# A change to a kernel

A Trainium2 kernel in Tile. Each change is traced through the code before it is run; then its result is given, and at the end why.

## The inputs

From the reference program:

~~~python
D_MODEL = 1024
BATCH = 1
SEQ = 512
DEPTH = 1
CHUNK = 64
D_MIX = D_MODEL
D_LRU = D_MIX // 2
D_SGU = D_MIX - D_LRU
LRU_HEADS = 8
LRU_HEAD_DIM = D_LRU // LRU_HEADS
CONV_WIDTH = 4
LRU_C = 8.0
SGU_HEADS = 8
SGU_HEAD_DIM = D_SGU // SGU_HEADS
SGU_BLOCK = 128
N_GROUPS = 4
EXPERTS_PER_GROUP = 8
N_EXPERTS = N_GROUPS * EXPERTS_PER_GROUP
TOP_K = 2
D_EXPERT = D_MODEL // 2
MOE_BLOCK = 512
EPS = 1e-6
kernel_name = "hybrid_rglru_gmlp_hmoe_block"
_drawn_inputs = setup_inputs
def setup_inputs(seed: int = 0) -> dict:
    key = jax.random.key(seed)
    ks = jax.random.split(key, 32)
    f32 = jnp.float32
    L = DEPTH
    nrm = lambda k, shape, scale: jax.random.normal(k, shape, f32) * scale
    gain = lambda k, shape: 1.0 + 0.01 * jax.random.normal(k, shape, f32)
    base = jax.random.uniform(ks[10], (L, D_LRU), f32, 0.9, 0.999) ** (1.0 / LRU_C)
    lru_lambda = jnp.log(base) - jnp.log1p(-base)
    return {
        "x": nrm(ks[0], (BATCH, SEQ, D_MODEL), 1.0),
        "c": nrm(ks[1], (BATCH, D_MODEL), 1.0),
        "ada_w": nrm(ks[2], (L, D_MODEL, 6 * D_MODEL), D_MODEL ** -0.5),
        "ada_b": nrm(ks[3], (L, 6 * D_MODEL), 0.01),
        "norm1_g": gain(ks[4], (L, D_MODEL)),
        "w_in": nrm(ks[5], (L, D_MODEL, 2 * D_MIX), D_MODEL ** -0.5),
        "conv_w": nrm(ks[6], (L, CONV_WIDTH, D_LRU), CONV_WIDTH ** -0.5),
        "conv_b": nrm(ks[7], (L, D_LRU), 0.01),
        "gate_a_w": nrm(ks[8], (L, LRU_HEADS, LRU_HEAD_DIM, LRU_HEAD_DIM), LRU_HEAD_DIM ** -0.5),
        "gate_a_b": nrm(ks[9], (L, D_LRU), 0.01),
        "gate_i_w": nrm(ks[11], (L, LRU_HEADS, LRU_HEAD_DIM, LRU_HEAD_DIM), LRU_HEAD_DIM ** -0.5),
        "gate_i_b": nrm(ks[12], (L, D_LRU), 0.01),
        "lru_lambda": lru_lambda,
        "sgu_ln_g": gain(ks[13], (L, D_SGU)),
        "sgu_ln_b": nrm(ks[14], (L, D_SGU), 0.01),
        "sgu_w": nrm(ks[15], (L, SGU_HEADS, SGU_BLOCK, SGU_BLOCK), SGU_BLOCK ** -0.5),
        "sgu_b": gain(ks[16], (L, SGU_HEADS, SGU_BLOCK)),
        "w_out": nrm(ks[17], (L, D_MIX, D_MODEL), D_MIX ** -0.5),
        "norm2_g": gain(ks[18], (L, D_MODEL)),
        "router_group_w": nrm(ks[19], (L, D_MODEL, N_GROUPS), D_MODEL ** -0.5),
        "router_group_b": nrm(ks[20], (L, N_GROUPS), 0.01),
        "router_expert_w": nrm(ks[21], (L, D_MODEL, N_EXPERTS), D_MODEL ** -0.5),
        "router_expert_b": nrm(ks[22], (L, N_EXPERTS), 0.01),
        "expert_w1": nrm(ks[23], (L, N_EXPERTS, D_MODEL, D_EXPERT), D_MODEL ** -0.5),
        "expert_w3": nrm(ks[24], (L, N_EXPERTS, D_MODEL, D_EXPERT), D_MODEL ** -0.5),
        "expert_w2": nrm(ks[25], (L, N_EXPERTS, D_EXPERT, D_MODEL), D_EXPERT ** -0.5),
        "final_g": gain(ks[26], (D_MODEL,)),
    }
def setup_inputs(seed=0):
    import zlib
    import numpy as np
    out = dict(_drawn_inputs(seed))
    spreads = {}
    factors = {'norm1_g': 12.86,
     'conv_b': 28.624,
     'gate_a_b': 64.0,
     'gate_i_b': 195.792,
     'sgu_ln_g': 200.0,
     'sgu_ln_b': 200.0,
     'sgu_b': 64.0,
     'norm2_g': 35.219,
     'router_group_b': 29.417,
     'router_expert_b': 118.173,
     'final_g': 164.374}
    for name, (base, spread) in spreads.items():
        noise = np.random.default_rng([zlib.crc32(name.encode()), seed]).standard_normal(out[name].shape)
        drawn = base * np.exp(spread * noise) if base else spread * noise
        out[name] = __import__('jax').numpy.asarray(drawn.astype(out[name].dtype))
    for name, factor in factors.items():
        out[name] = (out[name] * factor).astype(out[name].dtype)
    return out
~~~

## The kernel

This version passes the check below. Parts that the changes do not touch are left out, as marked.

~~~python
import numpy as np
import concourse.bass as bass
import concourse.tile as tile
from concourse import mybir
from concourse._compat import with_exitstack
from contextlib import ExitStack
F32 = mybir.dt.float32
F32R = mybir.dt.float32r
BF = mybir.dt.bfloat16
I32 = mybir.dt.int32
AF = mybir.ActivationFunctionType
OP = mybir.AluOpType
AX = mybir.AxisListType
P = 128
S, D, KD = 512, 1024, 8
NT = S // P
E, F, FC = 32, 512, 4
SLOT = 64
FIXED = 4
MID = 14
SMALL = E - FIXED - 2 - MID
CAP = ((FIXED, 64), (1, 96), (1, 32), (MID, 64), (SMALL, 32))
PAIRS = [(FIXED + 2 + i, 2) for i in range(0, MID, 2)]
QUADS = [(FIXED + 2 + MID + i, 4) for i in range(0, SMALL, 4)]
BLOCKS = [(0, 2), (2, 2), QUADS[0], PAIRS[0], (FIXED, 2), PAIRS[1], PAIRS[2], QUADS[1], *PAIRS[3:], QUADS[2]]
NB = len(BLOCKS)
OVER_AT = 11
FB, FA = 4, 3
F0 = 2
NOVER = 16
WP, WQ = 5, 2
RING = ["wp"] * WP + ["l8"] + ["wq"] * WQ + ["ft"] * 4
FIRST = ["wp"] * WP + ["wq"] * WQ + ["ft"] * 4 + ["l8"] * 3
WARM = 18
EPS = 1e-6
LAST = tuple((slice(c, c + 256), 4) for c in range(0, 1024, 256))
@with_exitstack
def trunk(ctx, tc, a, out):
    nc = tc.nc
    sync, act, pool, dve, pe = nc.sync, nc.scalar, nc.gpsimd, nc.vector, nc.tensor
    ctx.enter_context(tc.manual_schedule(engines={mybir.EngineType.SP}))
    const = ctx.enter_context(tc.tile_pool(name="const", bufs=1))
    wp = ctx.enter_context(tc.tile_pool(name="wp", bufs=WP))
    small = ctx.enter_context(tc.tile_pool(name="small", bufs=2))
    psum = ctx.enter_context(tc.tile_pool(name="psum", bufs=2, space=bass.MemoryType.PSUM))
    ft = ctx.enter_context(tc.tile_pool(name="ft", bufs=2))
    front = ctx.enter_context(ExitStack())
    fp = front.enter_context(tc.tile_pool(name="fp", bufs=1))
    mixer = ctx.enter_context(ExitStack())
    fa = mixer.enter_context(tc.tile_pool(name="fa", bufs=1, side="right"))
    ring = ["h", "y", "c"]
    turn = [0]
    def bank(tag=None, shape=(P, 512), dt=F32):
        if tag is None:
            tag = ring[turn[0] % 3]
            turn[0] += 1
        return psum.tile(list(shape), dt, name=tag)
    def wtile(shape):
        return wp.tile(list(shape), F32, name="w8")
    def w8r():
        return ft.tile([P, 2, 2, 512], F32R, name="w8r", bufs=4)
    def t4(shape):
        return ft.tile(list(shape), F32, name="w8r", bufs=4)
    def t2(shape):
        return ft.tile(list(shape), F32, name="t2", bufs=6)
    def l8(dt=F32):
        return const.tile([P, 4, S], dt, name="l8", bufs=5)
    def split(hi, lo, src):
        act.activation(hi, src, AF.Copy)
        dve.tensor_tensor(lo, src, hi.bitcast(F32), op=OP.subtract)
    def three(o, w, x, first, last):
        pe.matmul(o, w[0], x[0], start=first, stop=False)
        pe.matmul(o, w[1], x[0], start=False, stop=False)
        pe.matmul(o, w[0], x[1], start=False, stop=last)
    def paired(v):
        return v.rearrange("p (k c i) -> p k i c", c=P, i=2)
    def parity(v):
        return v.rearrange("p (m i) -> p i m", i=2)
    def rep(v, n):
        return v.rearrange("p (a o) -> p a o", o=1).to_broadcast([P, v.shape[1], n])
    off = {}
    rows = []
    def load_rows(q, tile_, items):
        n = 0
        for name, ap in items:
            ap = ap.rearrange("(k p) -> k p", p=P)
            k = ap.shape[0]
            q.dma_start(tile_[n:n + k], ap)
            off[name] = n
            n += k
        return n
    by_hand = ctx.enter_context(ExitStack())
    by_hand.enter_context(tc.manual_schedule())
    rows_a = fa.tile([P, P], F32, name="rows_a")
    rows_b = fa.tile([P, P], F32, name="rows_b")
    pool.memset(rows_a, 0.0)
    pool.memset(rows_b, 0.0)
    rows_c = fa.tile([KD, P], F32, name="rows_c")
    x2 = const.tile([P, NT, D], F32, name="x2")
# ... lines 100 to 104 left out
    jp = fa.tile([P, P], F32, name="jp")
    pool.iota(jp, pattern=[[1, P]], base=0, channel_multiplier=-1, allow_small_or_imprecise_dtypes=True)
    ident = const.tile([P, P], F32, name="ident")
    dve.tensor_scalar(ident, jp, 0.0, None, op0=OP.is_equal)
    identr = const.tile([P, P], F32R, name="identr")
    dve.tensor_copy(identr, ident)
    before = fp.tile([P, P], BF, name="before")
    dve.tensor_scalar(before, jp, 0.0, None, op0=OP.is_gt)
    ones = fp.tile([P, P], BF, name="ones")
    dve.memset(ones, 1.0)
    onesf = fa.tile([P, 64], F32, name="onesf")
    dve.memset(onesf, 1.0)
    pidx = fa.tile([P, P], F32, name="pidx")
    pool.iota(pidx, pattern=[[0, P]], base=0, channel_multiplier=1, allow_small_or_imprecise_dtypes=True)
    slot = const.tile([P, P], F32, name="slot")
    pool.iota(slot, pattern=[[1, P]], base=1, channel_multiplier=0, allow_small_or_imprecise_dtypes=True)
    eidx = fp.tile([P, 1, E], F32, name="eidx")
    pool.iota(eidx, pattern=[[0, 1], [1, E]], base=0, channel_multiplier=0, allow_small_or_imprecise_dtypes=True)
    gidx = fp.tile([P, 4, 8], F32, name="gidx")
    pool.iota(gidx, pattern=[[1, 4], [0, 8]], base=0, channel_multiplier=0, allow_small_or_imprecise_dtypes=True)
    ge = fa.tile([P, 5], F32, name="ge")
    for j in range(5):
        dve.tensor_scalar(ge[:, j:j + 1], pidx[:, :1], 32.0 * j, None, op0=OP.is_ge)
    of4 = const.tile([P, 2, 4], F32, name="of4")
    of2 = const.tile([P, 2, 2], F32, name="of2")
    of31 = const.tile([P, 2, 2], F32, name="of31")
# ... lines 131 to 134 left out
    cap = const.tile([P, E], F32, name="cap")
# ... lines 136 to 139 left out
    quad = fp.tile([P, P], F32, name="quad")
# ... lines 141 to 143 left out
    eps = const.tile([P, 1], F32, name="eps")
# ... lines 145 to 148 left out
    class Ada:
        def __init__(self, pieces):
            self.pieces = pieces
        def load(self):
# ... lines 153 to 156 left out
            for kk in range(2):
# ... lines 158 to 163 left out
                self.w.append(t)
        def mm(self, kk=None):
            if kk != 1:
                self.ps = bank("m")
            for k in range(KD) if kk is None else range(4 * kk, 4 * kk + 4):
                j = k % 4
                pe.matmul(self.ps[32 * j:32 * j + 32], cond[:, k:k + 1].to_broadcast([P, 32]), self.w[k // 4][:, j, :],
                          start=(k < 4), stop=(k >= 4), tile_position=(0, 32 * j))
            if kk != 0:
                self.m = t2((P, 512))
                act.activation(self.m, self.ps, AF.Copy)
        def columns(self, second):
            ps = bank("m", (P, 4))
            for q in range(4):
                m = paired(self.m)[:, q // 2, q % 2] if second else self.m[:, q * P:(q + 1) * P]
                pe.matmul(ps[:, q:q + 1], m, quad[:, 0:1], start=True, stop=True)
            return ps
        def row(self, t):
            ps = bank("m")
            pe.matmul(ps, quad, self.m, start=True, stop=True)
            dve.tensor_tensor(t, ps, t, op=OP.add)
    class Block:
        def __init__(self, src):
            self.src, self.raw, self.r = src, [], []
        def load(self, kk):
            raw = wtile((P, 4, 512))
            sync.dma_start(raw, self.src[:, 4 * kk:4 * kk + 4, :])
            self.raw.append(raw)
        def split(self, k):
            raw = self.raw[k // 4][:, k % 4]
            if k % 2 == 0:
                self.parts = w8r()
            hi, lo = self.parts[:, k % 2, 0], self.parts[:, k % 2, 1]
            act.activation(hi, raw, AF.Copy)
            self.r.append((hi, lo))
            return lambda: dve.tensor_tensor(lo, raw, hi.bitcast(F32), op=OP.subtract)
# ... lines 200 to 221 left out
    def spread(t, ap):
        sync.dma_start(t, bass.AP(tensor=ap.tensor, offset=ap.offset, ap=[[0, P], [1, t.shape[1]]]))
    sbb = fa.tile([P, 4, P], F32, name="sbb")
    src = a["sgu_b"][0].rearrange("(c h) i -> h c i", h=2)
# ... lines 226 to 229 left out
    for kk in range(2):
# ... lines 231 to 233 left out
    for name in ("gate_a_w", "gate_i_w"):
        t = fa.tile([P, 4, P], F32, name=name)
        pool.memset(t, 0.0)
        src = a[name][0].rearrange("(c h) d e -> h d c e", h=2)
# ... lines 238 to 240 left out
    g1b = fp.tile([P, D], F32, name="g1b")
# ... lines 242 to 250 left out
    wr = fp.tile([P, KD, 40], F32, name="wr")
# ... lines 252 to 255 left out
    rb = fp.tile([P, 40], F32, name="rb")
# ... lines 257 to 259 left out
    g2b = const.tile([P, D], F32, name="g2b")
# ... lines 261 to 266 left out
    for kk in range(2):
        b_o[1].load(kk)
    def rstd_of(ms):
        n = ms.shape[1]
        v = small.tile([P, n], F32, name=f"rs_v{n}")
        r = small.tile([P, n], F32, name=f"rs_r{n}")
        t = small.tile([P, n], F32, name=f"rs_t{n}")
# ... lines 274 to 281 left out
    cond = fp.tile([P, KD], F32, name="cond")
# ... lines 283 to 286 left out
    warm = fa.tile([P, 1], F32, name="warm")
    act.activation(warm, ident[:, 0:1], AF.Sqrt)
    def keep_warm(n):
        pt = bank("m", (P, P))
        for i in range(n):
            pe.matmul(pt, ident, ident, start=True, stop=True)
    keep_warm(WARM)
    cols_a = const.tile([P, 64], F32, name="cols_a")
    cols_b = fa.tile([P, P], F32, name="cols_b")
    cols_g = fp.tile([P, 24], F32, name="cols_g")
    def ca(name, k, n=1):
        return cols_a[:, off[name] + k:off[name] + k + n]
    def cg(name, k):
        return cols_g[:, off[name] + k:off[name] + k + 2]
    def cb_(name, k):
        return cols_b[:, off[name] + k:off[name] + k + 1]
    ss = fp.tile([P, NT], F32, name="ss")
    hl = const.tile([P, KD, S], F32R, name="b16l")
    hh = const.tile([P, KD, S], F32R, name="b16h")
# ... lines 306 to 308 left out
    def norm1(t):
        if t == 0:
            dve.scalar_tensor_tensor(xns[t], x2[:, t, :], 1.0 / D, x2[:, t, :], op0=OP.mult, op1=OP.mult,
                                     accum_out=ss[:, t:t + 1])
        else:
            act.activation(xns[t], x2[:, t, :], AF.Square, scale=1.0 / 32.0, accum_out=ss[:, t:t + 1])
        dve.tensor_scalar(xns[t], x2[:, t, :], rstd_of(ss[:, t:t + 1]), None, op0=OP.mult)
    def turn1(t):
        for kk in range(2):
            pt = bank(shape=(P, 4, P))
            for q in range(4):
                pe.transpose(pt[:, q, :], xns[t][:, (4 * kk + q) * P:(4 * kk + q + 1) * P], ident)
            turns.append(pt)
    def turned1(t):
        act.activation(hT[0][:, :, t * P:(t + 1) * P], turns[2 * t], AF.Copy)
        dve.tensor_copy(hT[1][:, :, t * P:(t + 1) * P], turns[2 * t + 1])
    s1 = const.tile([P, 2, KD], F32, name="s1")
    s2c = const.tile([P, 2, KD], F32, name="s2c")
    def modulate(u, q, s):
        second = s is s2c
        ps = u.columns(second)
        t = small.tile([P, 2], F32, name="modt")
        gain, shift, scale = (cg(name, 8 * i + 2 * q) if second else ca(name, 8 * i + 2 * q, 2)
                              for name, i in ((("g2n", 0), ("ada2", 0), ("ada2", 1)) if second else
                                              (("g1n", 0), ("ada", 0), ("ada", 1))))
        dve.scalar_tensor_tensor(t, ps[:, 2:4], 1.0, scale, op0=OP.add, op1=OP.add)
        dve.tensor_tensor(s[:, 1, 2 * q:2 * q + 2], ps[:, 0:2], shift, op=OP.add)
        dve.tensor_tensor(s[:, 0, 2 * q:2 * q + 2], t, gain, op=OP.mult)
    def normed(k):
        hs = [(j, hT[j // 4][:, j % 4, :], s1[:, 0, j:j + 1], s1[:, 1, j:j + 1]) for j in (k, k + 1)]
        for j, h, g, b in hs:
            act.activation(hh[:, j, :], h, AF.Identity, scale=g, bias=b)
        for j, h, g, b in hs:
            dve.tensor_scalar(h, h, g, b, op0=OP.mult, op1=OP.add)
            dve.tensor_tensor(hl[:, j, :], h, hh[:, j, :].bitcast(F32), op=OP.subtract)
# ... lines 344 to 346 left out
    def high_to(n):
        while done[0] < min(n, len(flat)):
            b, k = flat[done[0]]
            rest.append(b.split(k))
            done[0] += 1
    def low():
        while rest:
            rest.pop(0)()
    def split_to(n):
        while done[0] < min(n, len(flat)):
            high_to(done[0] + 1)
            low()
    def proj_step(b, k, ps, cs=range(4)):
        w, x = b.r[k], (hh[:, k, :], hl[:, k, :])
        for n, (i, j) in enumerate(((0, 0), (1, 0), (0, 1))):
            for c in cs:
                sl = slice(c * P, (c + 1) * P)
                lhs, rhs = (x[j][:, sl], w[i]) if b is b_v else (w[i][:, sl], x[j])
                pe.matmul(ps[c], lhs, rhs, start=(k == 0 and n == 0), stop=(k == KD - 1 and n == 2))
    def banks4():
        return [bank() for c in range(4)]
# ... lines 368 to 425 left out
    wT = fa.tile([P, 8, P], F32, name="wT")
# ... lines 427 to 433 left out
    sp = fa.tile([P, 10, 4], F32, name="sp")
# ... lines 435 to 451 left out
    hb = fa.tile([P, 8], F32, name="hb")
    dve.tensor_scalar(hb, cols_b[:, off["gab"]:off["gab"] + 8], 0.5, None, op0=OP.mult)
    xc = l8()
    def conv(c):
        dve.tensor_scalar(xc[:, c, :], xr[:, c, :], cb_("cw", 12 + c), cb_("cb", c), op0=OP.mult, op1=OP.add)
        for s in range(1, 4):
            dve.scalar_tensor_tensor(xc[:, c, s:], xr[:, c, :S - s], cb_("cw", 4 * (3 - s) + c), xc[:, c, s:],
                                     op0=OP.mult, op1=OP.add)
# ... lines 460 to 490 left out
    mv = fa.tile([P, NT, 2], F32, name="mv")
    for t in range(NT):
        st = small.tile([P, 6], F32, name="bst")
# ... lines 494 to 500 left out
    def lru_a(c):
        q, al, xi = t2s[c], ra[:, c, :], ia[:, c, :]
        dve.scalar_tensor_tensor(q, al, 1.0, q, op0=OP.add, op1=OP.mult)
        pool.tensor_scalar(al, q, -1.0, 1.0, op0=OP.mult, op1=OP.add)
        dve.tensor_tensor(xi, xi, xc[:, c, :], op=OP.mult)
        dve.scalar_tensor_tensor(q, al, 1.0, q, op0=OP.add, op1=OP.mult)
        act.activation(q, q, AF.Sqrt)
    def lru_b(c):
        q, al, xi = t2s[c], ra[:, c, :], ia[:, c, :]
        dve.tensor_tensor(xi, xi, q, op=OP.mult)
        dve.tensor_tensor_scan(xi, al, xi, 0.0, op0=OP.mult, op1=OP.add)
# ... lines 512 to 571 left out
    wq = ctx.enter_context(tc.tile_pool(name="wq", bufs=WQ, side="right"))
    nh = const.tile([P, NT, D], F32R, name="b16h")
    nl = const.tile([P, NT, D], F32R, name="b16l")
    def out_step(hf, t, k, ps):
        y, sl = yy[k // 4], slice(t * P, (t + 1) * P)
        three(ps, (y[0][:, k % 4, sl], y[1][:, k % 4, sl]), b_o[hf].r[k], k == 0, k == KD - 1)
    def out_add(hf, t, ps):
        cs = slice(hf * 512, (hf + 1) * 512)
        mx = t2((P, 512))
        dve.tensor_tensor(mx, ps, g1b[:, cs], op=OP.mult)
        dve.tensor_tensor(x2[:, t, cs], x2[:, t, cs], mx, op=OP.add)
    def chunk(k):
        return slice((k % 2) * 512 + (k // 2) * P, (k % 2) * 512 + (k // 2 + 1) * P)
    ss2 = fp.tile([P, NT, 2], F32, name="ss2")
    xTs = [[None, None] for t in range(NT)]
    def turned(hf, t):
        cs = slice(hf * 512, (hf + 1) * 512)
        pt = bank("m", (P, 4, P))
        for q in range(4):
            k = 4 * hf + q
            pe.transpose(pt[:, q, :], paired(x2[:, t])[:, k // 2, k % 2], ident)
        xTs[t][hf] = t2((P, 4, P))
        act.activation(nl[:, t, cs], x2[:, t, cs], AF.Square, scale=1.0 / 32.0, accum_out=ss2[:, t, hf:hf + 1])
        act.activation(xTs[t][hf], pt, AF.Copy)
# ... lines 596 to 615 left out
    for kk in range(2):
        dve.tensor_copy(brep[kk], rep(sh2[:, 4 * kk:4 * kk + 4], P))
    def logit_bias():
        ps = bank("m", (P, 40))
        for k in range(KD):
            pe.matmul(ps, brep[k // 4][:, k % 4, :], wr[:, k, :], start=(k == 0), stop=(k == KD - 1))
        dve.tensor_tensor(rb, ps, rb, op=OP.add)
        for k in range(KD):
            pool.tensor_scalar(wr[:, k, :], wr[:, k, :], a2[:, k:k + 1], None, op0=OP.mult)
    lg = fp.tile([P, NT, 40], F32, name="lg")
    rs2 = [None] * NT
    chosen = fp.tile([P, NT, E], BF, name="chosen")
    ohs = fp.tile([P, NT, 2, E], F32, name="ohs")
    gtop = fp.tile([P, NT, 8], F32, name="gtop")
    etop = fp.tile([P, NT, 8], F32, name="etop")
    rank = const.tile([P, NT, E], F32, name="rank")
    g4b = const.tile([P, 2, NT, 4 * SLOT], F32R, name="l8", bufs=5)
    lps = [None] * NT
    def logits(t, hf):
# ... lines 635 to 640 left out
        s2 = small.tile([P, 1], F32, name="s2")
# ... lines 642 to 646 left out
    def route(t):
        gl, el = lg[:, t, 0:8], lg[:, t, 8:40]
        gi = small.tile([P, 8], mybir.dt.uint32, name="gi")
        ei = small.tile([P, 8], mybir.dt.uint32, name="ei")
        other = small.tile([P, 4, 8], F32, name="other")
# ... lines 652 to 660 left out
    def ranks(t):
        ps = bank("m", (P, E))
        for tt in range(t):
            pe.matmul(ps, ones, chosen[:, tt, :], start=(tt == 0), stop=False)
        pe.matmul(ps, before, chosen[:, t, :], start=(t == 0), stop=True)
        dve.scalar_tensor_tensor(rank[:, t, :], ps, 1.0, chosen[:, t, :], op0=OP.add, op1=OP.mult)
        onehot(g4b[:, 0, t:t + 1, :], rank[:, t:t + 1, 0:4], 4, SLOT)
    def parts(t, eng=None):
        for hf in range(2):
            cs = slice(hf * 512, (hf + 1) * 512)
            lo, hi = [v[:, t].rearrange("p (i h m) -> p h i m", i=2, h=2)[:, hf] for v in (nl, nh.bitcast(F32))]
            if eng is pool:
                xn = t2((P, 512))
                pool.tensor_scalar(xn, x2[:, t, cs], rs2[t], None, op0=OP.mult)
                pool.tensor_tensor(lo, parity(xn), hi, op=OP.subtract)
                continue
            dve.scalar_tensor_tensor(lo, parity(x2[:, t, cs]), rs2[t], hi, op0=OP.mult, op1=OP.subtract)
    def onehot(g, rk, ne, ns):
        n = g.shape[1]
        dve.tensor_tensor(g.rearrange("p t (e i) -> p t e i", e=ne),
                          slot[:, :ns].rearrange("p (a b i) -> p a b i", a=1, b=1).to_broadcast([P, n, ne, ns]),
                          rk.rearrange("p t (e o) -> p t e o", o=1).to_broadcast([P, n, ne, ns]), op=OP.is_equal)
        return g
    g4s = [g4b[:, q % 2] for q in range((NB + 1) // 2)]
    def gather0(t, i=None):
        if i is None:
            gather0(t, 0)
            gather0(t, 1)
        else:
            src = (nh, nl)[i]
            for k in range(KD):
                pe.matmul(acc[k // 2][:, k % 2, :], src[:, t, chunk(k)], g4s[0][:, t, :],
                          start=(t == 0 and i == 0 and k % 2 == 0), stop=(t == NT - 1 and i == 1),
                          skip_group_check=True)
    def scale_shift(o, ps, k):
        if k % 2:
            dve.tensor_scalar(o, ps, a2[:, k:k + 1], sh2[:, k:k + 1], op0=OP.mult, op1=OP.add)
        else:
            act.activation(o, ps, AF.Identity, scale=a2[:, k:k + 1], bias=sh2[:, k:k + 1])
    turned(0, 0)
    logit_bias()
    by_hand = ExitStack()
# ... lines 703 to 734 left out
    xT4b = [const.tile([P, KD, 4 * SLOT], F32, name="l8", bufs=5)]
# ... lines 736 to 739 left out
    gd = fp.tile([P, NT, 4], F32, name="gd")
    gsum = fp.tile([P, NT], F32, name="gsum")
    wt = fp.tile([P, 5, NT], F32, name="wt")
# ... lines 743 to 746 left out
    dve.tensor_reduce(gsum, gd, axis=AX.X, op=OP.add)
# ... lines 748 to 755 left out
    total, key, at, place, count, order = [pw[:, i] for i in range(6)]
# ... lines 757 to 765 left out
    dve.tensor_scalar(at[:, 0:FIXED], eidx[:, 0, 0:FIXED], float(nf), None, op0=OP.add)
    def along(v, n):
        return v.rearrange("p (o e) -> p o e", o=1).to_broadcast([P, n, v.shape[1]])
    h = nf // 2
    for e in range(FIXED, E, h):
        t = t2((P, h, nf))
        dve.tensor_tensor(t, along(key[:, FIXED:], h), rep(key[:, e:e + h], nf), op=OP.is_gt)
        dve.tensor_reduce(at[:, e:e + h], t, axis=AX.X, op=OP.add)
    dve.tensor_copy(place[:, 0:FIXED], eidx[:, 0, 0:FIXED])
    dve.tensor_copy(count[:, 0:FIXED], total[:, 0:FIXED])
    for e in range(FIXED, E, h):
        t = t2((P, h, nf))
        dve.tensor_tensor(t, along(at[:, FIXED:], h), rep(order[:, e:e + h], nf), op=OP.is_equal)
        for o, v in ((place, eidx[:, 0]), (count, total)):
            u = t2((P, h, nf))
            dve.tensor_tensor(u, t, along(v[:, FIXED:], h), op=OP.mult)
            dve.tensor_reduce(o[:, e:e + h], u, axis=AX.X, op=OP.add)
    expert = const.tile([P, E], I32, name="expert")
    dve.tensor_copy(expert, place)
    oh = ohs.rearrange("p t i e -> p (t i) e")
    u = t2((P, 2 * NT, E))
    dve.tensor_tensor(u, oh, along(at, 2 * NT), op=OP.mult)
    dve.tensor_reduce(tp[:, 0].rearrange("p t i -> p (t i)"), u, axis=AX.X, op=OP.add)
    u = t2((P, NT, 2, E))
    for i in range(2):
        dve.tensor_tensor(u[:, :, i], ohs[:, :, i], rank, op=OP.mult)
    dve.tensor_reduce(tp[:, 1].rearrange("p t i -> p (t i)"), u.rearrange("p t i e -> p (t i) e"), axis=AX.X,
                      op=OP.add)
    dve.tensor_tensor(oh, along(order, 2 * NT), rep(tp[:, 0].rearrange("p t i -> p (t i)"), E), op=OP.is_equal)
    u = t2((P, NT, 2, E))
    dve.tensor_tensor(u.rearrange("p t i e -> p (t i) e"), oh, rep(tp[:, 1].rearrange("p t i -> p (t i)"), E),
                      op=OP.mult)
    dve.tensor_tensor(rank, u[:, :, 0], u[:, :, 1], op=OP.add)
    for i in range(2):
        dve.tensor_tensor(ohs[:, :, i, :], ohs[:, :, i, :], rep(wt[:, 3 + i], E), op=OP.mult)
    dve.tensor_tensor(ohs[:, :, 0, :], ohs[:, :, 0, :], ohs[:, :, 1, :], op=OP.add)
    wtp = const.tile([P, NT, 2, E], F32R, name="wtp")
    act.activation(wtp[:, :, 0, :], ohs[:, :, 0, :], AF.Copy)
    dve.tensor_tensor(wtp[:, :, 1, :], ohs[:, :, 0, :], wtp[:, :, 0, :].bitcast(F32), op=OP.subtract)
    dve.tensor_tensor(count, count, cap, op=OP.subtract)
    nb = t2((P, 2, E))
    dve.tensor_scalar(nb[:, 0], count, 0.5, None, op0=OP.is_ge)
    for j in range(1, (S - 1) // P + 1):
# ... lines 809 to 811 left out
    upto = const.tile([P, 2, E], F32, name="upto")
    dve.tensor_tensor_scan(upto[:, 1], nb[:, 1], nb[:, 0], 0.0, op0=OP.mult, op1=OP.add)
    dve.tensor_tensor(upto[:, 0], upto[:, 1], nb[:, 0], op=OP.subtract)
    n_over = const.tile([P, 1], I32, name="n_over")
    dve.tensor_copy(n_over, upto[:, 1, E - 1:E])
    over_le = t2((P, NOVER, E))
    dve.tensor_tensor(over_le, upto[:, 1:2, :].to_broadcast([P, NOVER, E]),
                      rep(slot[:, 0:NOVER], E), op=OP.is_lt)
    over_e = fp.tile([P, NOVER], F32, name="over_e")
    dve.tensor_reduce(over_e, over_le, axis=AX.X, op=OP.add)
    dve.tensor_tensor(over_le, eidx.to_broadcast([P, NOVER, E]), rep(over_e, E), op=OP.is_equal)
    dve.tensor_tensor(over_le, over_le, along(place, NOVER), op=OP.mult)
    dve.tensor_reduce(over_e, over_le, axis=AX.X, op=OP.add)
    over_id = const.tile([P, NOVER], I32, name="over_id")
    dve.tensor_copy(over_id, over_e)
    def gather_units(g, xT, ks):
        n = g.shape[2]
        hold = {}
        def unit(k, part):
            if part == 0:
                if k % 2 == 0 or "ps" not in hold:
                    hold["ps"] = bank("m", (P, 2, n))
                hold[k] = hold["ps"][:, k % 2, :]
            for t in (0, 1) if part == 0 else (2, 3):
                for i, src in enumerate((nh, nl)):
                    pe.matmul(hold[k], src[:, t, chunk(k)], g[:, t, :],
                              start=(t == 0 and i == 0), stop=(t == NT - 1 and i == 1))
            if part == 1:
                scale_shift((xT() if callable(xT) else xT)[:, k, :], hold[k], k)
        return [(lambda k=k, part=part: unit(k, part)) for k in ks for part in range(2)]
    ex = None
    def combine_units(cT, yh, yl):
        def unit(t, hf):
            cs = slice(hf * 512, (hf + 1) * 512)
            ps = bank("c")
            for i, y in enumerate((yh, yl)):
                pe.matmul(ps, cT[:, t, :], y[:, cs], start=(i == 0), stop=(i == 1))
            dve.tensor_tensor(x2[:, t, cs], x2[:, t, cs], ps, op=OP.add)
        return [(lambda t=t, hf=hf: unit(t, hf)) for hf in range(2) for t in range(NT)]
    def transposed_onehot(g, cT):
        pt = bank("m", (P, NT, P), F32R)
        for t in range(NT):
            pe.transpose(pt[:, t, :], g[:, t, :], identr)
        act.activation(cT, pt.bitcast(F32), AF.Copy)
    def hidden_t(gt):
        pt = bank("m", (P, FC, P))
        for q in range(FC):
            pe.transpose(pt[:, q, :], gt[:, q * P:(q + 1) * P], ident)
        gT = ex.tile([P, FC, P], F32, name="gT")
        act.activation(gT, pt, AF.Copy)
        return gT
    def expert_out(mm, yh, yl):
        ys = [bank("y") for hf in range(2)]
        mm(ys)
        for hf, y in enumerate(ys):
            cs = slice(hf * 512, (hf + 1) * 512)
            yf = t2((P, 512))
            dve.tensor_tensor(yf, y, g2b[:, cs], op=OP.mult)
            split(yh[:, cs], yl[:, cs], yf)
    front.close()
    ex = ctx.enter_context(tc.tile_pool(name="ex", bufs=2))
    slots = []
    def slot8(shape):
        if not slots:
            slots.extend(RING)
        kind = slots.pop(0)
        if kind == "wp":
            return wp.tile(list(shape), F32, name="w8")
        if kind == "wq":
            return wq.tile(list(shape), F32, name="w8q")
        if kind == "ft":
            return ft.tile(list(shape), F32, name="w8r", bufs=4)
        return const.tile(list(shape), F32, name="l8", bufs=5)
    def rows_of(src, f):
        i = D // f
        return src.rearrange("e (k p i) f -> p (e k) (i f)", p=P, i=i)
    def weights(src, f):
        v, r = rows_of(src, f), []
        for kk in range(0, v.shape[1], 2):
            t = slot8((P, 2, D))
            sync.dma_start(t, v[:, kk:kk + 2])
            w = t.rearrange("p k (i f) -> p (k i) f", f=f)
            r += [w[:, q, :] for q in range(w.shape[1])]
        return r
    experts = {}
    class Weights:
        def __init__(self, name, b, f, cs=None, n=1):
            if b not in experts:
                experts[b] = []
                for e in range(BLOCKS[b][0], BLOCKS[b][0] + BLOCKS[b][1]):
                    if e >= FIXED:
                        e = nc.values_load(expert[0:1, e:e + 1], engines=[mybir.EngineType.SP], min_val=FIXED,
                                           max_val=E - 1)
                    experts[b].append(bass.ds(e, 1))
            self.cs, self.f, self.n = cs, f, n
            if cs is None:
                self.src = [rows_of(a[name][0, e], f) for e in experts[b]]
            else:
                self.src = [a[name][0, e].rearrange("e (k p) f -> p (e k) f", p=P)[:, :, cs] for e in experts[b]]
            self.r = [[] for e in experts[b]]
            self.todo = [(j, k) for k in range(0, self.src[0].shape[1], n) for j in range(0, len(self.src), 2)]
        def load(self, most=2 * KD):
            for q in range(min(most, len(self.todo))):
                j0, k = self.todo.pop(0)
                t = slot8((P, 2, self.n, self.src[0].shape[2]))
                for j in range(2):
                    sync.dma_start(t[:, j], self.src[j0 + j][:, k:k + self.n])
                    w = t[:, j] if self.cs else t[:, j].rearrange("p k (i f) -> p (k i) f", f=self.f)
                    self.r[j0 + j] += [w[:, q, :] for q in range(w.shape[1])]
    def block_weights(b):
        if b == NB - 1:
            w2 = [Weights("expert_w2", b, D, cs, n) for cs, n in LAST]
        else:
            w2 = [Weights("expert_w2", b, D)]
        return Weights("expert_w1", b, F), Weights("expert_w3", b, F), w2
    def columns(b):
        if BLOCKS[b][1] == 4:
            return [(32 * j, 32, j) for j in range(4)]
        if BLOCKS[b][0] == FIXED:
            return [(32 * j, 32, j // 3) for j in range(4)]
        return [(64 * j, 64, j) for j in range(2)]
    def block(b, along, early, before_y, after):
# ... lines 934 to 936 left out
        w1, w3, w2 = block_weights(b) if b != 1 else second
        if b == 0:
# ... lines 939 to 944 left out
            second[0].load(2)
            w1.load()
            xT4b.append(const.tile([P, KD, 4 * SLOT], F32, name="l8", bufs=5))
            kept.append(const.tile([P, 2, D], F32R, name="l8", bufs=5))
        else:
            for w in [w1, w3] + w2:
                w.load()
        w1, w3, w2 = w1.r, w3.r, [w.r for w in w2]
        yb = kept[0]
        sl = slice((b % 2) * P, (b % 2 + 1) * P)
        g, xT = g4s[b // 2][:, :, sl], xT4b[b // 2 % 2][:, :, sl]
        def up(w, units=()):
            h = bank("h")
            for k in range(KD):
                for c, n, j in cols:
                    pe.matmul(h[c:c + n], xT[:, k, c:c + n], w[j][k],
                              start=(k == 0), stop=(k == KD - 1), tile_position=(0, c))
                for u in units[k:k + 1]:
                    u()
            return h
        if b == 0:
            h3 = up(w3)
        h1 = up(w1, along)
        s = t2((P, F))
        act.activation(s, h1, AF.Silu)
        if last:
            act.activation(over_i, s[:, 0:1], AF.Sqrt, scale=0.0, bias=eps)
        ps = bank("m", (P, 2, np_))
        for t in range(NT):
            pe.matmul(ps, g[:, t, :], wtp[:, t, :, p0:p0 + np_], start=(t == 0), stop=(t == NT - 1))
        ws = small.tile([P, 9], F32, name="ws")
# ... lines 976 to 978 left out
        cT = ex.tile([P, NT, P], F32R, name="cT")
# ... lines 980 to 982 left out
        if b > 0:
            h3 = up(w3)
        gt = t2((P, F))
        dve.scalar_tensor_tensor(gt, s, ws[:, 8:9], h3, op0=OP.mult, op1=OP.mult)
        for u in before_y:
            u()
        gT = hidden_t(gt)
        if b > 0:
            for u in after:
                u()
        yh, yl = yb[:, 0], yb[:, 1]
        def mm(ys, i=None):
            for q in range(FC):
                for hf, y in enumerate(ys):
                    for c, n, j in cols:
                        w = w2[0][j][q][:, hf * F:(hf + 1) * F] if i is None else w2[i][j][q]
                        pe.matmul(y[c:c + n], gT[:, q, c:c + n], w,
                                  start=(q == 0), stop=(q == FC - 1), tile_position=(0, c))
        if last:
            return cT, mm
# ... lines 1003 to 1005 left out
                u()
        return combine_units(cT, yh, yl)
    over_i = const.tile([P, 1], F32, name="over_i")
    def over_block(number, i):
        me = small.tile([P, 2, E], F32, name="me")
        v = small.tile([P, 8], F32, name="ov")
        dve.tensor_scalar(me[:, 0], upto[:, 0], over_i, None, op0=OP.is_le)
        dve.scalar_tensor_tensor(me[:, 0], upto[:, 1], over_i, me[:, 0], op0=OP.is_gt, op1=OP.mult)
        e = nc.values_load(over_id[0:1, number], engines=[mybir.EngineType.SP], min_val=0, max_val=E - 1)
        w1, w3, w2 = [weights(a[name][0, bass.ds(e, 1)], f)
                      for name, f in (("expert_w1", F), ("expert_w3", F), ("expert_w2", D))]
        dve.scalar_tensor_tensor(me[:, 1], upto[:, 0], 1.0, me[:, 0], op0=OP.mult, op1=OP.mult,
                                 accum_out=v[:, 1:2])
        dve.tensor_tensor(v[:, 2:3], over_i, v[:, 1:2], op=OP.subtract)
        dve.scalar_tensor_tensor(me[:, 1], cap, 1.0, me[:, 0], op0=OP.mult, op1=OP.mult, accum_out=v[:, 0:1])
        dve.scalar_tensor_tensor(v[:, 2:3], v[:, 2:3], float(P), v[:, 0:1], op0=OP.mult, op1=OP.add)
        dve.tensor_scalar(over_i, over_i, 1.0, None, op0=OP.add)
        for t in range(NT):
            dve.scalar_tensor_tensor(me[:, 1], rank[:, t, :], 1.0, me[:, 0], op0=OP.mult, op1=OP.mult,
                                     accum_out=v[:, 4 + t:5 + t])
        dve.tensor_scalar(v[:, 4:8], v[:, 4:8], v[:, 2:3], None, op0=OP.subtract)
        g = g4b[:, i, :, 0:P]
        onehot(g, rep(v[:, 4:8], 1), 1, P)
        ps = bank("m", (P, 2, E))
        for t in range(NT):
            pe.matmul(ps, g[:, t, :], wtp[:, t, :, :], start=(t == 0), stop=(t == NT - 1))
        ws = small.tile([P, 2, E], F32, name="wso")
        wc = small.tile([P, 1], F32, name="wco")
        dve.scalar_tensor_tensor(ws, ps, 1.0,
                                 me[:, 0].rearrange("p (o e) -> p o e", o=1).to_broadcast([P, 2, E]),
                                 op0=OP.mult, op1=OP.mult, accum_out=wc)
        cT = ex.tile([P, NT, P], F32R, name="cT")
        transposed_onehot(g, cT)
        spare = xT4b[i].rearrange("p (h k) s -> p h (k s)", h=2)
        xe = spare[:, 0]
        for hf in range(2):
            cs = slice(hf * 512, (hf + 1) * 512)
            ps = bank("c")
            for t in range(NT):
                pe.matmul(ps, g[:, t, :], nh[:, t, cs], start=(t == 0), stop=False)
                pe.matmul(ps, g[:, t, :], nl[:, t, cs], start=False, stop=(t == NT - 1))
            act.activation(xe[:, cs], ps, AF.Copy)
        xT = spare[:, 1].rearrange("p (k s) -> p k s", k=KD)
        for k in range(KD):
            pt = bank("m", (P, P))
            pe.transpose(pt, xe[:, chunk(k)], ident)
            scale_shift(xT[:, k, :], pt, k)
        hs = []
        for w in (w1, w3):
            h = bank("h")
            for k in range(KD):
                pe.matmul(h, xT[:, k, :], w[k], start=(k == 0), stop=(k == KD - 1))
            hs.append(h)
        s = t2((P, F))
        act.activation(s, hs[0], AF.Silu)
        gt = t2((P, F))
        dve.scalar_tensor_tensor(gt, s, wc, hs[1], op0=OP.mult, op1=OP.mult)
        gT = hidden_t(gt)
        yh, yl = kept[0][:, 0], kept[0][:, 1]
        def mm(ys):
            for q in range(FC):
                for hf, y in enumerate(ys):
                    pe.matmul(y, gT[:, q, :], w2[q][:, hf * F:(hf + 1) * F], start=(q == 0), stop=(q == FC - 1))
        expert_out(mm, yh, yl)
        for u in combine_units(cT, yh, yl):
            u()
    comb = []
    second, kept = [], []
    def onehots(b):
        g = g4s[b // 2][:, :, (b % 2) * P:(b % 2 + 1) * P]
        p0, n = BLOCKS[b]
        if p0 == FIXED:
            onehot(g[:, :, 0:96], rank[:, :, p0:p0 + 1], 1, 96)
            onehot(g[:, :, 96:P], rank[:, :, p0 + 1:p0 + 2], 1, 32)
        else:
            onehot(g, rank[:, :, p0:p0 + n], n, P // n)
    by_hand = ExitStack()
    by_hand.enter_context(tc.manual_schedule(engines={mybir.EngineType.PE}))
    for b in range(NB):
        q = b // 2
        n = min(2, NB - 2 * (q + 1))
        gath = []
        if n > 0:
            if b % 2 == 0:
                for i in range(n):
                    onehots(2 * (q + 1) + i)
            gath = gather_units(g4s[q + 1][:, :, 0:n * P], lambda q=q, n=n: xT4b[(q + 1) % 2][:, :, 0:n * P],
                                range(4 * (b % 2), 4 * (b % 2) + 4))
        fill = []
        for i in range(8):
            fill += comb[i:i + 1] + gath[i:i + 1]
        if b == NB - 1:
            comb = block(b, fill, [], [], [])
        elif b == 0:
            comb = block(b, [], [], fill[:F0], fill[F0:])
        else:
            n = max(0, len(fill) - FB - FA)
            comb = block(b, [], fill[:n], fill[n:n + FB], fill[n + FB:])
        if b == OVER_AT:
            by_hand.close()
            for u in comb:
                u()
            comb = []
            n = nc.values_load(n_over[0:1, :], min_val=0, max_val=NOVER)
            dve.memset(over_i, 0.0)
            with tc.If(n > 0):
                with tc.For_i(0, n, 1) as i:
                    over_block(bass.ds(i, 1), q % 2)
            by_hand.enter_context(tc.manual_schedule(engines={mybir.EngineType.PE}))
        if b == NB - 2:
            fg = xT4b[((NB - 1) // 2 + 1) % 2].rearrange("p (h k) s -> p h (k s)", h=2)[:, 0]
            for hf in range(2):
                gain = t2((P, 4, P))
                dve.tensor_copy(gain, rep(ca("fg", 4 * hf, 4), P))
                ps = bank("m")
                for q in range(4):
                    pe.matmul(ps[:, q * P:(q + 1) * P], gain[:, q, :], ident, start=True, stop=True)
                dve.tensor_scalar(fg[:, hf * 512:(hf + 1) * 512], ps, -0.5, None, op0=OP.mult)
    by_hand.close()
    by_hand.enter_context(tc.manual_schedule())
    cT, mm = comb
    o = out[0].rearrange("(t p) d -> p t d", p=P)
    fin = const.tile([P, len(LAST) + 4, NT], F32, name="fin")
    tags = ["c", "m", "c", "m", "h"]
    ncomb = [0]
    def y_part(i):
        cs = LAST[i][0]
        n = cs.stop - cs.start
        y = bank("y", (P, n))
        mm([y], i)
        yf = t2((P, n))
        dve.tensor_tensor(yf, y, g2b[:, cs], op=OP.mult)
        if i == len(LAST) - 1:
            return ((cT.bitcast(F32), yf),)
        yh, yl = kept[0][:, 0, cs], kept[0][:, 1, cs]
        split(yh, yl, yf)
        return (cT, yh), (cT, yl)
    n_parts = len(LAST)
    ms, base, both, v, r = [fin[:, n_parts - 1 + i] for i in range(5)]
    def combine_part(i, parts):
        cs = LAST[i][0]
        n = cs.stop - cs.start
        for t in range(NT):
# ... lines 1149 to 1153 left out
            dve.tensor_tensor(xc, xc, ps, op=OP.add)
            sq = t2((P, n))
            act.activation(sq, xc, AF.Square, scale=1.0 / 32.0, accum_out=fin[:, i, t:t + 1])
            if i < n_parts - 2:
# ... lines 1158 to 1162 left out
    def scales(ts):
        dve.tensor_tensor(v[:, ts], ms[:, ts], both[:, ts], op=OP.add)
        dve.reciprocal(r[:, ts], r[:, ts])
        dve.tensor_tensor(both[:, ts], r[:, ts], r[:, ts], op=OP.mult)
        dve.tensor_tensor(v[:, ts], v[:, ts], both[:, ts], op=OP.mult)
        dve.scalar_tensor_tensor(r[:, ts], v[:, ts], -3.0, r[:, ts], op0=OP.add, op1=OP.mult)
    def finish(t):
        rt = r[:, t:t + 1]
        act.activation(x2[:, t, 0:512], x2[:, t, 0:512], AF.Copy, scale=rt)
        dve.scalar_tensor_tensor(x2[:, t, 512:], x2[:, t, 512:], rt, fg[:, 512:], op0=OP.mult, op1=OP.mult)
        for hf in (1, 0):
            sync.dma_start(o[:, t, hf * 512:(hf + 1) * 512], x2[:, t, hf * 512:(hf + 1) * 512])
# ... lines 1175 to 1187 left out
_INS = ["x", "c", "ada_w", "ada_b", "norm1_g", "w_in", "conv_w", "conv_b", "gate_a_w", "gate_a_b", "gate_i_w",
        "gate_i_b", "lru_lambda", "sgu_ln_g", "sgu_ln_b", "sgu_w", "sgu_b", "w_out", "norm2_g", "router_group_w",
        "router_group_b", "router_expert_w", "router_expert_b", "expert_w1", "expert_w3", "expert_w2", "final_g"]
def kernel(**inputs):
# ... lines 1192 to 1195 left out
    for name in _INS:
        v = np.ascontiguousarray(inputs[name])
        arrays[f"in_{name}"] = v
        aps[name] = nc.dram_tensor(f"in_{name}", v.shape, mybir.dt.from_np(v.dtype), kind="ExternalInput").ap()
    out = nc.dram_tensor("out_0", (1, S, D), F32, kind="ExternalOutput").ap()
# ... lines 1201 to 1205 left out
~~~

## The check

Each version is built for the chip and then run in the instruction-level simulator with its race detector on. The run must end, and the outputs must be finite and agree with the reference within bounds. A version can fail by a data race, a semaphore race, a deadlock, NaN or inf, wrong values, a read of memory that it has not written, or a refusal by the build. The simulator fills memory that was never written with NaN and refuses most reads of bytes that still belong to an earlier tile. Tile gives a tile its slot at its first write; tiles of one tag take their slots in the order in which the code first writes them, while other ready work may be reordered; a deadlock over slots is found when the kernel is built. The race detector takes semaphore waits and drains, with what follows from them, as order. Queue order serves between TensorE's matmuls and transposes, except in the row-tile case below; on another engine it does not order a compute instruction's write after an earlier compute instruction's read, whatever the distance. It also counts as data races, when nothing orders them, two engines on one PSUM bank and 32-partition quadrant, reads included; two matmuls from different row tiles of one tiling mode into one bank and quadrant; and two Pool instructions in which different Q7 cores both read or both write the same 16 partitions, the cores being counted from each operand's start partition. A wait on an engine's compute instruction covers its earlier compute instructions. Most reads of SBUF or PSUM bytes last written under another tensor's name are refused, padding included.

## Change 1, to the kernel above

~~~diff
--- before.py
+++ after.py
@@ -24,6 +24,7 @@
 QUADS = [(FIXED + 2 + MID + i, 4) for i in range(0, SMALL, 4)]
 BLOCKS = [(0, 2), (2, 2), QUADS[0], PAIRS[0], (FIXED, 2), PAIRS[1], PAIRS[2], QUADS[1], *PAIRS[3:], QUADS[2]]
 NB = len(BLOCKS)
+OVER_ON = [mybir.EngineType.PE, mybir.EngineType.Activation, mybir.EngineType.DVE, mybir.EngineType.Pool]
 OVER_AT = 11
 FB, FA = 4, 3
 F0 = 2
@@ -889,7 +890,7 @@
         v, r = rows_of(src, f), []
         for kk in range(0, v.shape[1], 2):
             t = slot8((P, 2, D))
-            sync.dma_start(t, v[:, kk:kk + 2])
+            act.dma_start(t, v[:, kk:kk + 2])
             w = t.rearrange("p k (i f) -> p (k i) f", f=f)
             r += [w[:, q, :] for q in range(w.shape[1])]
         return r
@@ -1011,7 +1012,7 @@
         v = small.tile([P, 8], F32, name="ov")
         dve.tensor_scalar(me[:, 0], upto[:, 0], over_i, None, op0=OP.is_le)
         dve.scalar_tensor_tensor(me[:, 0], upto[:, 1], over_i, me[:, 0], op0=OP.is_gt, op1=OP.mult)
-        e = nc.values_load(over_id[0:1, number], engines=[mybir.EngineType.SP], min_val=0, max_val=E - 1)
+        e = nc.values_load(over_id[0:1, number], engines=[mybir.EngineType.Activation], min_val=0, max_val=E - 1)
         w1, w3, w2 = [weights(a[name][0, bass.ds(e, 1)], f)
                       for name, f in (("expert_w1", F), ("expert_w3", F), ("expert_w2", D))]
         dve.scalar_tensor_tensor(me[:, 1], upto[:, 0], 1.0, me[:, 0], op0=OP.mult, op1=OP.mult,
@@ -1106,11 +1107,12 @@
             for u in comb:
                 u()
             comb = []
-            n = nc.values_load(n_over[0:1, :], min_val=0, max_val=NOVER)
+            n = nc.values_load(n_over[0:1, :], engines=OVER_ON, min_val=0, max_val=NOVER)
             dve.memset(over_i, 0.0)
-            with tc.If(n > 0):
-                with tc.For_i(0, n, 1) as i:
-                    over_block(bass.ds(i, 1), q % 2)
+            with ExitStack() as nested:
+                for i in range(NOVER):
+                    nested.enter_context(tc.If(n > i))
+                    over_block(slice(i, i + 1), q % 2)
             by_hand.enter_context(tc.manual_schedule(engines={mybir.EngineType.PE}))
         if b == NB - 2:
             fg = xT4b[((NB - 1) // 2 + 1) % 2].rearrange("p (h k) s -> p h (k s)", h=2)[:, 0]
~~~

### Trace

1. The hunks, in order.
 - Constant: adds `OVER_ON`, a list of four engines: PE, Activation, DVE and Pool. SP is absent.
 - `weights`: the load into a `slot8` tile moves from `sync` to `act`. Tags touched are `w8`, `w8q`, `w8r` and `l8`.
 - `over_block`: the register `e`, read from `over_id[0:1, number]`, now lives on Activation.
 - Block loop: `n` is loaded on `OVER_ON` only. The `tc.If` plus `tc.For_i` becomes sixteen nested `tc.If(n > i)`, with `over_block(slice(i, i + 1), q % 2)` unrolled in them.

2. Is any SP instruction left inside the conditionals, where SP has no `n`? `over_block` issues dve operations, the `values_load` (now Activation), `weights` (now `act.dma_start`), PE matmuls and transposes, `act.activation`, and calls to `onehot` (dve), `scale_shift` (dve or act), `transposed_onehot`, `hidden_t`, `expert_out` and `combine_units` (PE, dve, act). None of these names `sync`. `weights` has no other printed caller, since blocks use `Weights.load`, which keeps `sync` with SP registers. So every engine used in the body has both `n` and, for the address, `e`. Leaving SP out is consistent with the body.

3. Is the moved DMA legal? Source is `a[name][0, bass.ds(e, 1)]` through `rows_of`, F32 into an F32 tile: no cast, no accumulate, no transpose. The Trainium skill's DMA page says that Activation issues HWDGE DMAs as SP does, and that SP and Activation are the two such engines. Partition is dim 0 with 128 rows, and each partition gets 2 x 4 KiB. Descriptors are far below 65,535 per engine. The register is on the issuing engine. This operand is legal.

4. Shapes of the trip. For w1, f = 512 gives i = 2, D = 1024 rows = 4 x 128 x 2, v = [128, 4, 1024], so kk = 0, 2: two tiles. w3 takes two likewise. For w2, 512 rows with i = 1 and k = 4 also give two. That makes six `slot8` tiles per block.

5. Ring phase. `RING` has 5 + 1 + 2 + 4 = 12 entries. The old body was traced once and took six. The new code traces 16 x 6 = 96 = 8 x 12, so block 12 starts where it would have started with no overflow block, six entries away from before. Does that matter? Every entry holds 8 KiB per partition: [P, 2, D] is 2 x 1024 x 4 = 8192 bytes, and the last block's pieces (P, 2, 4, 256) are also 8192. The `l8` tag holds `g4b`, two `xT4b` tiles, `kept` and one ring tile: five of `bufs=5`. Four long-lived plus one circulating still fits at any phase. No new tag and no growth in space.

6. Slot deadlock. Trip 0 takes six entries, trip 1 the other six, trip 2 reuses those of trip 0, whose last readers are the matmuls of trip 0. Trip 2 lies within the If of trip 0 and later in code, so the wait points backwards. Trip 15 likewise waits on 13. Block 12 waits on tiles of the last trips. `act.dma_start` waits on the Activation queue itself: could Activation block while PE needs it? At trip i + 2 the DMA waits for PE reads of trip i. PE there needs `gT`, written by Activation in trip i, earlier in code. The tiles of one tag are first written in code order. Activation and PE are not under manual schedule here: `by_hand.close()` ran, and the outer one names SP only. Ready work may be reordered, but the scheduler allocates a slot only from what has been released, so no cycle is visible.

7. Indexing. NB = 3 + 1 + 1 + 2 + 1 + 4 + 1 = 13. At `OVER_AT` = 11, q = 5, so i in `over_block` is 1. `g = g4b[:, 1, :, 0:P]` is `g4s[5]`, last used by blocks 10 and 11. Block 12 uses `g4s[6]` = `g4b[:, 0]` and `xT4b[0]`. `spare` is `xT4b[1]`. Nothing that block 12 needs is overwritten. The `fg` written later at b = 11 (NB - 2) uses `xT4b[(6 + 1) % 2]` = `xT4b[1]`, also free by then, in code order after the conditionals.

8. `number`. It was `bass.ds(i, 1)` with a runtime i; now it is `slice(0, 1)` through `slice(15, 16)`. `over_id` is [P, NOVER] with NOVER = 16, so index 15 is in range, and the whole tile is written by `dve.tensor_copy(over_id, over_e)` before. The shape of `over_id[0:1, number]` is [1, 1] as before.

9. Values. `over_i` starts at 0 and grows by 1.0 per trip; trip i runs only if n > 0, ..., n > i, hence exactly n trips for n up to 16. With n = 0 nothing runs, with n = 3 trips 0, 1 and 2 run. This is the old count. `me`, `v`, `ws`, `wc` and `cT` are fresh tiles per trip, each written before being read; `v[:, 0:3]` and `v[:, 4:8]` are written before use, and column 3 is not read.

10. Same-engine and cross-engine hazards. `over_i` is incremented after `v[:, 2:3]` reads it, tracked by Tile. `kept[0]`, `spare` and `g` are rewritten in trip i + 1 after PE reads in trip i. The back edge's barrier used to separate trips; now only access-derived waits do, and Tile records those for straight code. PSUM banks come from `bank("c")`, `"m"`, `"h"` and `"y"`, two each, with releases tracked.

11. Removed waits: the loop's drains, barriers and semaphore resets. They also ordered SP. SP now may reach block 12's loads while the others are inside the conditionals. Its loads go into slots last read by PE in trips 14 or 15, or in earlier ones. Does SP overwrite a live slot? The writes need the releases of those tiles, so SP waits on semaphores of PE and of the Activation DMAs. If a trip is skipped, those semaphores must still reach the awaited values. How Tile balances a skipped branch is not in the printed lines. It must do so for any engine that waits later, and the four branching engines can carry it. A cascade of nested ifs is a provided form of loop in Tile. No printed line shows a failure.

12. Registers. `n` has one per engine for the cascade, with constant comparisons. Activation gets `e` sixteen times, each used in its own six DMAs and then dead. No build limit can be formed from the text. Code size grows, but no limit on that is printed.

13. Weighing. Shapes, indices, slots, engine legality and trip counts all close. The riskiest new access is SP's block 12 load into a slot that an Activation DMA and PE matmuls used inside a conditional that SP does not enter. It is closed by the slot release that depends on all accessors, with the balancing of skipped branches as the remaining doubt (a hang or a refusal if absent). The forecast is that this version should pass.

Verdict before the run: it passes the check (chance of passing: 66 in 100).

### Result

The version deadlocked.

~~~text
DeadlockException: Deadlock detected!
Tile l8_5088 (needed by I-4895, BassTileConditionalBlock from kernel.py::1112) is waiting for a slot of tag 'l8' (without tag= or offset=, a tile's tag is its name) of pool 'const' (bufs=5); only 4 of that tag's slots are held (by l8_1571, l8_2006, l8_2162, l8_2163), but this control-flow block can't start until as many are free as its body uses.
If the tiles on a line above must be live at the same time, raise bufs= for their tag or give some of them another tag.
  line 1203, in kernel: with tile.TileContext(nc) as tc:
~~~

## Trying a fix

The message says that the conditional block from line 1112 cannot start: it needs more `l8` slots than are free, with 4 of `bufs=5` held. Those are `g4b`, two `xT4b` tiles and `kept[0]`, all live across the cascade, so one slot is free. Unrolling sets it off: 16 trips times six `slot8` calls are 96 entries, eight turns of `RING`, so eight ring tiles fall on `l8` inside the nested blocks, where the loop's body took six entries once, hence at most one. The block claims slots for its whole body, so one circulating slot is not enough, contrary to step 5. The repair tried here keeps `l8` out of the bodies' weight loads. Raising `bufs` would cost 16 KiB or more; choosing tags in `over_block` costs nothing and leaves `Weights.load` alone.

~~~diff
--- before.py
+++ after.py
@@ -1014,4 +1014,5 @@
         dve.scalar_tensor_tensor(me[:, 0], upto[:, 1], over_i, me[:, 0], op0=OP.is_gt, op1=OP.mult)
         e = nc.values_load(over_id[0:1, number], engines=[mybir.EngineType.Activation], min_val=0, max_val=E - 1)
+        slots[:] = ["wp"] * 3 + ["wq"] + ["ft"] * 2
         w1, w3, w2 = [weights(a[name][0, bass.ds(e, 1)], f)
                       for name, f in (("expert_w1", F), ("expert_w3", F), ("expert_w2", D))]
~~~

Each trip takes exactly six entries: three `w8`, one `w8q` and two `w8r`, within 5, 2 and 4 slots, and none on `l8`. Block 12 then starts at the head of `RING`; its 24 loads are two turns, of equal tile size. The cascade may claim every slot of those three tags, but their earlier tiles are finished weights. Nested blocks with SP outside them remain the untested risk, as does another tag with long-lived tiles. Passing is more likely than not. Chance of passing: 64 in 100.

The patched version was refused by the build.

~~~text
ValueError: tc.If if_I-7535: instruction I-9731 in arm block tile_context_49_kernel_if_I-4895_true_if_I-5071_true_if_I-5247_true_if_I-5423_true_if_I-5599_true_if_I-5775_true_if_I-5951_true_if_I-6127_true_if_I-6303_true_if_I-6479_true_if_I-6655_true_if_I-6831_true_if_I-7007_true_if_I-7183_true_if_I-7359_true_if_I-7535_false executes on engine SP, but the condition value is only available on Activation, DVE, PE, Pool — engines without the condition value skip the If's arms entirely, so this work would never execute and anything synchronizing with it would deadlock at the join. Make the condition value available on SP (e.g. values_load(..., engines=...) or alloc_registers(..., engines=...) that include it), or move this work out of the If.
  line 1204, in kernel: with tile.TileContext(nc) as tc:
~~~

### A second try, on top of the first

The wait for `l8` is gone: the schedule now gets past the slots, and a fault that it hid shows. The message names I-9731, an instruction on SP in the false arm of the sixteenth nested If, while `n` exists only on Activation, DVE, PE and Pool. The code writes no false arm and nothing on `sync` in `over_block`, and the error comes at the exit of `TileContext`. So the instruction is likely one that Tile adds to bring a skipped arm's waits and counts level with the taken one. Step 2 judged SP by printed calls only. `OVER_ON`, added by the change, leaves SP out. SP needs `n` to enter the arms; the added instruction has no printed line that could be moved, so the list is the place. The weight DMAs and `e` stay on Activation.

~~~diff
--- before.py
+++ after.py
@@ -25,5 +25,6 @@
 BLOCKS = [(0, 2), (2, 2), QUADS[0], PAIRS[0], (FIXED, 2), PAIRS[1], PAIRS[2], QUADS[1], *PAIRS[3:], QUADS[2]]
 NB = len(BLOCKS)
-OVER_ON = [mybir.EngineType.PE, mybir.EngineType.Activation, mybir.EngineType.DVE, mybir.EngineType.Pool]
+OVER_ON = [mybir.EngineType.PE, mybir.EngineType.Activation, mybir.EngineType.DVE, mybir.EngineType.Pool,
+           mybir.EngineType.SP]
 OVER_AT = 11
 FB, FA = 4, 3
~~~

With SP in `OVER_ON`, all five engines hold `n`, so no engine can lack the condition in any arm. The kernel before the change loaded `n` without an engine list and also branched with SP under its manual order. The new cost is one register on SP and its branches. Still untested are the sixteen-deep nesting, the counts at skipped arms and any race between trips that the loop's barrier used to close. Passing is likelier than not. Chance of passing: 76 in 100.

The patched version passed the check.

The run confirms that both hunks together pass; it was not run on a chip. The patch cures the fault for the check. The first hunk alone removed the slot wait; the second was tested only with it. SP must enter the arms again, so the change's SP-free conditionals are given up. "16 KiB or more" is unfounded: one more `l8` slot holds 8 KiB per partition, and the number needed is not shown. What I-9731 does remains a guess. Another place to mend may be `slot8`, skipping `"l8"` inside the cascade; that was not run.

## Why change 1 failed

Two rules decide the case, both from the build's messages. A control-flow block "can't start until as many are free as its body uses", and because `nested.enter_context(tc.If(n > i))` stays open, the outermost body includes every later trip. The need cannot be one slot for every tile written: the patched nest writes 48 `w8` tiles over five slots and passed. Whether it is a smaller peak or a count capped at the tag's slots is not shown; once the trips took no `l8`, that wait was gone.

The second rule concerns the engines: those without the condition value "skip the If's arms entirely". An SP instruction stood in an arm even though `over_block` names no SP call, so printed calls do not bound the engines that an arm contains.

Before the change, `tc.For_i` traced one body, whose six consecutive ring entries hold at most one `l8`, and the free slot could serve it. The load of `n` named no engines, and its conditional passed the build with SP's own DMAs inside it.

On a chip. The build stops while the instructions are being ordered, so no program exists and nothing reaches a chip.

The trace in hindsight. Step 5 went wrong at "four long-lived plus one circulating still fits at any phase". Its 96 entries are right, but it let the one free slot circulate inside the conditional as in straight code.

Step 6 repeated this. It noted that trip 2 "lies within the If of trip 0" and then relied on releases between trips. It never asked what the outer `tc.If` must have free before it starts.

Step 2 concluded that "Leaving SP out is consistent with the body" from printed calls. Step 11 came near the second fault: it asked how a skipped branch is balanced for SP, then assumed that "the four branching engines can carry it". The run after the first patch put an SP instruction in an arm and refused it. Step 13 then counted slots and engine legality among the things that "all close", and both were open. With both places mended, the patched version passed with the sixteen nested conditionals kept.

To carry over. When a runtime loop traced once becomes nested `tc.If` blocks, look, for each tag that the nest writes, for tiles that live across it, and ask whether the slots they leave meet what the outermost block must have free. That need can exceed one slot even where the trips would reuse one in turn, and it may reach the tag's whole `bufs`. Reuse that fits straight code may not satisfy a block's entry condition. Before leaving an engine out of the condition's load, allow for instructions in the arms that the source does not name.
